# Six-stage trunk: four feed-forward blocks and two mixers with RMS normalisation

A Trainium2 kernel in Tile, and a series of changes to it. Each change is traced through the code, then its result is given.

Six row tiles of activations stay in SBUF while `run` passes them through four feed-forward stages and two mixers, each fed by a norm object that transposes normalised rows into `big` tiles. Weights come from one generator: `fetch` loads them into `raw` tiles and splits them into high and low F32R halves in `whl` tiles, and `take` hands them out in stream order. Three feed-forward stages use `ffn_fast`, which builds each gate and up block from seven half-size products over the seven operands in `B` that `NormS.keep` writes. While the last `rows` or `out_pass` of a stage finishes each row tile, the next norm already works on it in `before` and `after`. Dependencies on tiles and the slot counts of `raw` (6), `big` (7), `whl` (8) and `ps` (8) order the engines.

## The inputs

The reference program's inputs, by name, type and shape:

~~~text
x_prompt: float32 [1, 512, 1024]
x_sample: float32 [1, 256, 1024]
norm_ffn: float32 [2, 2, 1024]
w_ffn_gate: float32 [2, 2, 1024, 2816]
w_ffn_up: float32 [2, 2, 1024, 2816]
w_ffn_down: float32 [2, 2, 2816, 1024]
norm_mix: float32 [2, 1024]
w_in_even: float32 [1, 1024, 2048]
s5_lam_re: float32 [1, 2, 32, 64]
s5_lam_im: float32 [1, 2, 32, 64]
s5_log_dt: float32 [1, 2, 32]
s5_b_re: float32 [1, 2, 32, 64, 16]
s5_b_im: float32 [1, 2, 32, 64, 16]
s5_c_re: float32 [1, 2, 32, 16, 64]
s5_c_im: float32 [1, 2, 32, 16, 64]
s5_d: float32 [1, 512]
s5_w_glu: float32 [1, 512, 512]
s5_b_glu: float32 [1, 512]
na_rpb: float32 [1, 8, 15, 31]
w_out_even: float32 [1, 1024, 1024]
w_in_odd: float32 [1, 1024, 1536]
gqa_sink: float32 [1, 16]
w_out_odd: float32 [1, 1024, 1024]
t5_table: float32 [32, 16]
norm_final: float32 [1024]
~~~

## The kernel

This version passes the check below. Parts that the changes do not touch are left out, as marked.

~~~python
import math
from collections import deque
from contextlib import ExitStack
import numpy as np
import concourse.bass as bass
import concourse.tile as tile
from concourse import mybir
from concourse.masks import make_identity
F32 = mybir.dt.float32
F32R = mybir.dt.float32r
I32 = mybir.dt.int32
AF = mybir.ActivationFunctionType
ALU = mybir.AluOpType
PSUM = bass.MemoryType.PSUM
DRAM = bass.MemoryType.DRAM
P = 128
DM = 1024
KM = DM // P
NP, NS = 512, 256
NT = NP + NS
DFF = 2816
NF = DFF // P
EPS = 1e-6
NEG = -1e30
GW = 64
RP, RS = NP // GW, NS // GW
CH = 8
NCH = NT // CH
NCP = NP // CH
G = 32
TILES = [4, 5, 0, 1, 2, 3]
MAGIC = 12582912.0
NA_Q = [(0, 128, 0, 256), (128, 128, 64, 256), (256, 128, 192, 256), (384, 128, 256, 256),
        (512, 128, 512, 160), (640, 128, 608, 160)]
NA_V = [(0, 128), (128, 128), (64, 128), (192, 128), (320, 128), (256, 128), (384, 128),
        (512, 128), (640, 32), (608, 128), (736, 32)]
NA_CH = [(0, 1), (2, 3), (3, 4), (5, 6), (7, 8), (9, 10)]
class Trunk:
    def __init__(self, ctx, tc, a, y_p, y_s):
        self.tc, self.nc, self.a, self.y_p, self.y_s = tc, tc.nc, a, y_p, y_s
        nc = self.nc
        self.cp = ctx.enter_context(tc.tile_pool(name="cp", bufs=1))
        self.xp = ctx.enter_context(tc.tile_pool(name="xp", bufs=1))
        self.wp = ctx.enter_context(tc.tile_pool(name="wp", bufs=1))
        self.pp = ctx.enter_context(tc.tile_pool(name="pp", bufs=8, space=PSUM))
        self.dp = ctx.enter_context(tc.tile_pool(name="dp", bufs=1, space=DRAM))
        self.ident = self.cp.tile([P, P], F32, name="ident")
        make_identity(nc, self.ident)
        warm = self.cp.tile([P, 1], F32, name="warm")
        nc.vector.memset(warm, 1.0)
        nc.scalar.activation(warm, warm, AF.Sqrt)
        self.x = [self.xp.tile([P, DM], F32, name=f"x{t}", tag=f"x{t}") for t in range(6)]
        self.queue = deque()
        self.look = 4
        self.stream = self.weights()
    def ps(self):
        return self.pp.tile([P, 512], F32, tag="ps", name="ps")
    def raw(self, src=None):
        r = self.wp.tile([P, 1024], F32, tag="raw", name="raw", bufs=6)
        if src is not None:
            self.nc.sync.dma_start(r, src)
        return r
    def big(self, shape, dt=F32, name="big"):
        return self.wp.tile(shape, dt, tag="big", name=name, bufs=7)
    def split(self, hl, lo, src):
        nc = self.nc
        nc.scalar.copy(hl, src)
        nc.vector.tensor_sub(lo, src, hl.bitcast(F32))
    def part(self, src):
        w = self.wp.tile([P, 2, 512], F32R, tag="whl", name="whl", bufs=8)
        self.split(w[:, 0], w[:, 1], src)
        return w
    def weights(self):
        v = self.nc.vector
        def block(n, *at):
            r = self.raw(self.a[n][at])
            for e in range(2):
                yield (n, *at, e), self.part(r[:, e * 512 : (e + 1) * 512])
        def down(q, b):
            for c in (2 * b, 2 * b + 1):
                yield from block("w_down", q, c)
        def plain(q):
            for b in range(NF // 2):
                for c in (2 * b, 2 * b + 1):
                    for n in ("w_gate", "w_up"):
                        yield from block(n, q, c)
                if b:
                    yield from down(q, b - 1)
            yield from down(q, NF // 2 - 1)
        def quad(n, q, b, cut=False):
            r1 = self.raw(self.a[n][q, 2 * b])
            a11, a12 = r1[:, :512], r1[:, 512:]
            k = lambda z: (n, q, b, z)
            yield k("11"), self.part(a11)
            if cut:
                yield k("12"), self.part(a12)
            r2 = self.raw(self.a[n][q, 2 * b + 1])
            a21, a22 = r2[:, :512], r2[:, 512:]
            s1, s2 = (self.wp.tile([P, 512], F32, tag="st", name="st", bufs=2) for _ in range(2))
            v.tensor_add(s1, a21, a22)
            v.tensor_sub(s2, s1, a11)
            yield k("s2"), self.part(s2)
            yield k("s1"), self.part(s1)
            v.tensor_sub(a21, a11, a21)
            yield k("s3"), self.part(a21)
            if not cut:
                yield k("12"), self.part(a12)
            v.tensor_sub(a12, a12, s2)
            yield k("s4"), self.part(a12)
            yield k("22"), self.part(a22)
        def fast(q):
            g, u = (quad(n, q, 0, True) for n in ("w_gate", "w_up"))
            for z in (g, u):
                yield next(z)
                yield next(z)
            yield from g
            yield from u
            for b in range(1, NF // 2):
                yield from quad("w_gate", q, b)
                yield from down(q, b - 1)
                yield from quad("w_up", q, b)
            yield from down(q, NF // 2 - 1)
        def out(n, kb, half):
            for e in range(2):
                yield from block(n, half, 2 * kb + e)
        yield from plain(0)
        for f in [0, 1, 2, 3] + [4 + e + h for h in range(4) for e in (8, 0, 4)]:
            yield from block("w_in_even", f)
        yield from out("w_out_even", 1, 0)
        for f in range(2):
            yield from block("s5_wg", f)
        for kb, half in ((1, 1), (0, 0), (0, 1)):
            yield from out("w_out_even", kb, half)
        yield from fast(1)
        yield from fast(2)
# ... lines 136 to 139 left out
        for f in range(8):
            yield from block("w_in_odd", f)
        for kb, half in ((0, 0), (0, 1), (1, 0), (1, 1)):
            yield from out("w_out_odd", kb, half)
        yield from fast(3)
    def fetch(self, n):
        while len(self.queue) < n:
            w = next(self.stream, None)
            if w is None:
                return
            self.queue.append(w)
    def take(self, *key):
        self.fetch(1)
        k, w = self.queue.popleft()
        assert k == key, (k, key)
        self.fetch(self.look)
        return w
    def norm_half(self, t, out):
        ss = self.cp.tile([P, 4], F32, tag="ss", name="ss", bufs=6)
        self.nc.scalar.activation(out[:, 0:512], self.x[t][:, 0:512], AF.Square, accum_out=ss[:, 0:1])
        self.nc.gpsimd.tensor_scalar(ss[:, 1:2], ss[:, 0:1], 1.0 / DM, EPS, ALU.mult, ALU.add)
        return ss
    def norm_rows(self, t, gb, out, ss, parts=1):
        nc = self.nc
        nc.scalar.activation(out[:, 512:1024], self.x[t][:, 512:1024], AF.Square, accum_out=ss[:, 2:3])
        nc.scalar.activation(ss[:, 3:4], ss[:, 2:3], AF.Sqrt, bias=ss[:, 1:2], scale=1.0 / DM)
        nc.vector.reciprocal(ss[:, 0:1], ss[:, 3:4])
        for e in range(parts):
            c = slice(e * DM // parts, (e + 1) * DM // parts)
            nc.vector.scalar_tensor_tensor(out[:, c], self.x[t][:, c], ss[:, 0:1], gb[:, c], ALU.mult, ALU.mult)
    def gain(self, row):
        gb = self.raw()
        self.nc.sync.dma_start(gb, row.partition_broadcast(P))
        return gb
    def ffn(self, q, norm, tail, extra=None):
        nc = self.nc
        hn = norm.hn
        with ExitStack() as ctx:
            fp = ctx.enter_context(self.tc.tile_pool(name=f"ffn{q}", bufs=1))
            pend = None
            for b in range(NF // 2):
                hs = []
                for c in (2 * b, 2 * b + 1):
                    wg, wu = ([self.take(n, q, c, e) for e in range(2)] for n in ("w_gate", "w_up"))
                    s, g, u = self.ps(), self.ps(), self.ps()
                    h = fp.tile([P, NT], F32, tag="h", name="h", bufs=2)
                    hl = fp.tile([P, 2, NT], F32R, tag="hl", name="hl", bufs=4)
# ... lines 187 to 190 left out
                    if c == 0:
                        norm.finish()
                    self.gemm(g, wg, hn, 0, NP)
                    self.gemm(u, wu, hn, 0, NP)
# ... lines 195 to 200 left out
                if b:
                    self.rows(*pend)
                pend = ([[z[:, i] for i in range(2)] for z in hs], q, b, {t: t for t in TILES})
            self.rows(*pend, tail())
    def gemm(self, o, w, act, k0, n, kk=range(KM), last=KM - 1):
        for k in kk:
            for j, i in ((0, 0), (0, 1), (1, 0)):
                self.nc.tensor.matmul(o, w[k // 4][:, j, k % 4 * P : (k % 4 + 1) * P], act[i][k // 4][:, k % 4, k0 : k0 + n],
                                      start=k == 0 and (j, i) == (0, 0), stop=k == last and (j, i) == (1, 0))
    def ffn_fast(self, q, norm, tail):
        nc = self.nc
        v = nc.vector
        B = norm.B
        H = NT // 2
        with ExitStack() as ctx:
            fp = ctx.enter_context(self.tc.tile_pool(name=f"ffn{q}", bufs=1))
            def ct():
                return fp.tile([P, H], F32, tag="ct", name="ct", bufs=10)
            def prod(o, w, z, first):
                for k in range(4):
                    for j, i in ((0, 0), (0, 1), (1, 0)):
                        nc.tensor.matmul(o, w[:, j, k * P : (k + 1) * P], B[z][:, i, k], start=first and k == 0 and (j, i) == (0, 0),
                                         stop=k == 3 and (j, i) == (1, 0), skip_group_check=True)
            def quad(n, b, use):
                bank = {}
                def get(z):
                    return self.take(n, q, b, z)
                def p1():
                    bank[1] = self.ps()[:, :H]
                    prod(bank[1], get("11"), "11", True)
                    bank["p1"] = ct()
                    nc.scalar.copy(bank["p1"], bank[1])
                def p2():
                    prod(bank[1], get("12"), "21", False)
                    use(0, 0, bank[1])
                def p6():
                    bank[2] = self.ps()[:, :H]
                    prod(bank[2], get("s2"), "t2", True)
                    bank["u2"] = ct()
                    v.tensor_add(bank["u2"], bank[2], bank["p1"])
                def p5():
                    bank[3] = self.ps()[:, :H]
                    prod(bank[3], get("s1"), "t1", True)
                    bank["r5"] = ct()
                    nc.scalar.copy(bank["r5"], bank[3])
                def p7():
                    prod(bank[2], get("s3"), "t3", False)
                    u3 = bank["u3"] = ct()
                    v.tensor_add(u3, bank[2], bank["p1"])
                    v.tensor_add(u3, u3, bank["r5"])
                    use(1, 1, u3)
                def p3():
                    prod(bank[3], get("s4"), "22", False)
                    u2 = bank["u2"]
                    v.tensor_add(u2, bank[3], u2)
                    use(0, 1, u2)
                def p4():
                    prod(bank[2], get("22"), "t4", False)
                    p1 = bank["p1"]
                    v.tensor_add(p1, bank[2], p1)
                    use(1, 0, p1)
                return (p1, p2, p6, p5, p7, p3, p4) if b == 0 else (p1, p6, p5, p7, p2, p3, p4)
            def pair(b):
                h = fp.tile([P, 2, NT], F32, tag="h", name="h", bufs=1)
                hl = fp.tile([P, 2, 2, NT], F32R, tag="hl", name="hl", bufs=1)
                at = lambda f, t: h[:, f, t * H : (t + 1) * H]
                def gate(f, t, z):
                    nc.scalar.activation(at(f, t), z, AF.Silu)
                def up(f, t, z):
                    v.tensor_mul(at(f, t), z, at(f, t))
                    self.split(hl[:, f, 0, t * H : (t + 1) * H], hl[:, f, 1, t * H : (t + 1) * H], at(f, t))
                return quad("w_gate", b, gate), quad("w_up", b, up), [[hl[:, f, i] for i in range(2)] for f in range(2)]
            pos = {t: n for n, t in enumerate((4, 5, 0, 1, 2, 3))}
            g, u, hs = pair(0)
            for s in (*g[:2], *u[:2]):
                s()
            norm.finish()
            self.look = 4
            for s in (*g[2:], *u[2:]):
                s()
            for b in range(1, NF // 2):
                pend = hs, q, b - 1, pos
                g, u, hs = pair(b)
                for s in g:
                    s()
                self.rows(*pend)
                for s in u:
                    s()
            self.rows(hs, q, NF // 2 - 1, pos, tail())
    def rows(self, hs, q, b, pos, tail=None):
        nc = self.nc
        wd = [[self.take("w_down", q, c, e) for e in range(2)] for c in (2 * b, 2 * b + 1)]
        for t in tail.order if tail else TILES:
            for half in range(2):
                o = self.ps()
                for n, (h, w) in enumerate(zip(hs, wd)):
                    for j, i in ((0, 0), (1, 0), (0, 1)):
                        nc.tensor.matmul(o, h[i][:, pos[t] * P : (pos[t] + 1) * P], w[half][:, j],
                                         start=n == 0 and (j, i) == (0, 0), stop=n == len(hs) - 1 and (j, i) == (0, 1))
                xs = self.x[t][:, half * 512 : (half + 1) * 512]
                nc.vector.scalar_tensor_tensor(xs, o, 0.5, xs, ALU.mult, ALU.add)
                if tail and half == 0:
                    tail.before(t)
            if tail:
                tail.after(t)
    def out_pass(self, name, kb, half, act, tail=None):
        nc = self.nc
        st = {}
        def step(n):
            if not st:
                st["t"] = tail and tail()
                st["w"] = [self.take(name, half, 2 * kb + e // 2, e % 2) for e in range(4)]
            t = (st["t"].order if tail else TILES)[n]
            o = self.ps()
            m = 0
            for k in range(4):
                for j, i in ((0, 0), (1, 0), (0, 1)):
                    nc.tensor.matmul(o, act(i, k)[:, t * P : (t + 1) * P], st["w"][k][:, j], start=m == 0, stop=m == 11)
                    m += 1
            xs = self.x[t][:, half * 512 : (half + 1) * 512]
            nc.vector.tensor_add(xs, o, xs)
            if tail:
                st["t"].before(t)
                st["t"].after(t)
        return [lambda n=n: step(n) for n in range(6)]
    def fgemm(self, f, hn, evac, norm=None, kk=KM):
        st = {}
        def part(n, k0, m, ks):
            if not st:
                st["w"] = [self.take(*z) for z in f]
            if ks[0] == 0:
                st["o"] = self.ps()[:, 0:m]
            self.gemm(st["o"], st["w"], hn, k0, m, ks, kk - 1)
            if ks[-1] == kk - 1:
                evac(st["o"], k0, m)
            if n == 0 and norm:
                norm.finish()
        h = kk // 2
        return [lambda: part(0, NP, NS, range(kk)), lambda: part(1, 0, NP, range(h)), lambda: part(2, 0, NP, range(h, kk))]
    def s5_matrices(self):
# ... lines 341 to 343 left out
        self.W1d = self.dp.tile([P, G, 2 * P], F32, name="W1d")
        self.W2d = self.dp.tile([P, G, 2 * P], F32, name="W2d")
        self.Ed = self.dp.tile([G, 32, 240], F32, name="Ed")
        self.Md = self.dp.tile([P, G, P], F32, name="Md")
        self.a8r = cp.tile([P, 2, 2, 16, 2], F32, name="a8r")
        self.a8i = cp.tile([P, 2, 2, 16, 2], F32, name="a8i")
        room = [[self.big([P, 3072], name=f"s5m{i}"), 0] for i in range(3)]
        def sm(shape=(P, G)):
            n = math.prod(shape[1:])
            r = next(r for r in room if r[1] + n <= 3072)
            z = r[0][: shape[0], r[1] : r[1] + n]
            r[1] += n
            names = " ".join("abcd"[: len(shape) - 1])
            return z.rearrange(f"p ({names}) -> p {names}", **{c: d for c, d in zip("abcd", shape[1:])}) if len(shape) > 2 else z
        yield
        prm = sm((P, 3, G))
# ... lines 360 to 386 left out
        exp(mag, zr)
        t, k, r, r2, sn, cs = sm(), sm(), sm(), sm(), sm(), sm()
        v.tensor_scalar(t, th, 1.0 / math.pi, MAGIC, ALU.mult, ALU.add)
        v.tensor_scalar(k, t, MAGIC, None, ALU.subtract)
# ... lines 391 to 395 left out
        v.scalar_tensor_tensor(r, k, -pc, r, ALU.mult, ALU.add)
        v.tensor_mul(r2, r, r)
        sc = [(-1) ** n / math.factorial(2 * n + 1) for n in range(8)]
        cc = [(-1) ** n / math.factorial(2 * n) for n in range(9)]
        v.tensor_scalar(sn, r2, sc[7], None, ALU.mult)
        for n in range(6, 0, -1):
            v.scalar_tensor_tensor(sn, sn, sc[n], r2, ALU.add, ALU.mult)
        v.scalar_tensor_tensor(sn, sn, 1.0, r, ALU.add, ALU.mult)
        v.tensor_scalar(cs, r2, cc[8], None, ALU.mult)
        for n in range(7, 0, -1):
            v.scalar_tensor_tensor(cs, cs, cc[n], r2, ALU.add, ALU.mult)
        v.tensor_scalar(cs, cs, 1.0, None, ALU.add)
        for f in (sn, cs):
# ... lines 409 to 431 left out
        v.memset(bb[:, :, G, :], 0.0)
        tmp = self.raw()[:, :512].rearrange("p (g c) -> p g c", c=16)
        crb, cib = (z.unsqueeze(2).to_broadcast([P, G, 16]) for z in (cr, ci))
        v.tensor_mul(tmp, b[:, 1], cib)
        v.tensor_mul(bb[:, 0, :G], b[:, 0], crb)
        v.tensor_sub(bb[:, 0, :G], bb[:, 0, :G], tmp)
        tmp2 = self.raw()[:, :512].rearrange("p (g c) -> p g c", c=16)
        v.tensor_mul(tmp2, b[:, 0], cib)
        v.tensor_mul(bb[:, 1, :G], b[:, 1], crb)
# ... lines 441 to 515 left out
    def mixer0(self, norm, tail):
        nc, a = self.nc, self.a
        hn, big = norm.hn, self.big
        Ud = self.dp.tile([CH, G // 8, P, NCH], F32, name="Ud")
        Yd = self.dp.tile([CH, G // 8, P, NCH], F32, name="Yd")
        with ExitStack() as ctx:
            mp = ctx.enter_context(self.tc.tile_pool(name="mix0", bufs=1))
            def row(dt=F32, name="row"):
                return mp.tile([P, NT], dt, tag="row", name=name, bufs=8)
            uT = big([P, 4, CH, NCH], name="uT")
            for f in range(4):
                def evac(o, k0, n, f=f):
                    c0 = k0 // CH
                    nc.scalar.copy(uT[:, f, :, c0 : c0 + n // CH].rearrange("p t n -> p n t"), o.rearrange("p (n t) -> p n t", t=CH))
                weave(self.fgemm(two("w_in_even", f), hn, evac, norm if f == 0 else None))
                nc.sync.dma_start(Ud[:, f].rearrange("t p n -> p t n"), uT[:, f])
            U = big([P, G, NCH], name="U")
# ... lines 533 to 535 left out
            def qkv(h):
                z = {}
                def one(e):
                    def evac(o, k0, n):
                        if e not in z:
                            z[e] = self.raw()[:, :NT] if e == 2 else row(name=("q", "k")[e])
                        r = RP if k0 == 0 else RS
                        nc.scalar.activation(z[e][:, k0 : k0 + n].rearrange("p (c r) -> p r c", r=r), o.rearrange("p (r c) -> p r c", r=r),
                                             AF.Copy, scale=GQ if e == 0 else 1.0)
                    return self.fgemm(two("w_in_even", 4 + 4 * e + h), hn, evac)
                def turn():
                    vt = [row(name="vt").rearrange("p (b n) -> p b n", n=P) for _ in range(2)]
                    for e, b in enumerate(range(0, len(NA_V), 3)):
                        pt = self.ps()[:, : 3 * P].rearrange("p (b n) -> p b n", n=P)
                        blk = NA_V[b : b + 3]
                        for c, (k0, nk) in enumerate(blk):
                            nc.tensor.transpose(pt[:nk, c], z[2][:, k0 : k0 + nk], self.ident)
                        o = vt[e // 2][:, e % 2 * 3 : e % 2 * 3 + len(blk)]
                        if all(nk == P for _, nk in blk):
                            nc.scalar.copy(o, pt)
                        else:
                            for c, (_, nk) in enumerate(blk):
                                nc.scalar.copy(o[:nk, c], pt[:nk, c])
                    qs[h] = z[0], z[1], [vt[c // 6][:, c % 6] for c in range(len(NA_V))]
                return one(2) + one(0) + one(1) + [turn]
            def na(h):
                ps, os = {}, {}
                def scores(t):
# ... lines 564 to 568 left out
                    p = mp.tile([P, 2, 256], F32, tag="nap", name="nap", bufs=2)
                    st = mp.tile([P, 6], F32, tag="nast", name="nast", bufs=4)
# ... lines 571 to 582 left out
                def turn(t):
                    p, nk = ps[t], NA_Q[t][3]
                    pt = self.ps().rearrange("p (e j n) -> p e j n", e=2, j=2)
                    pv = mp.tile([P, 2, 2, P], F32, tag="napt", name="napt", bufs=2)
                    for e in range(2):
                        for j in range(2):
                            m = min(P, nk - j * P)
                            nc.tensor.transpose(pt[:m, e, j], p[:, e, j * P : j * P + m], self.ident)
                    if nk == 256:
                        nc.scalar.copy(pv, pt)
                    else:
                        nc.scalar.copy(pv[:, :, 0], pt[:, :, 0])
                        nc.scalar.copy(pv[: nk - P, :, 1], pt[: nk - P, :, 1])
                    ps[t] = pv
# ... lines 597 to 621 left out
            S = []
# ... lines 623 to 638 left out
            def scan(i):
                n = 2 if i < NCH - NCP - 1 else 1
                at = lambda z, j: z[:, :, :, j : j + (n - 1) * NCP + 1 : NCP]
                t1 = [mp.tile([P, 2, 16, 2], F32, tag=f"t1{h}", name="t1", bufs=1)[:, :, :, :n] for h in range(2)]
                t2 = [mp.tile([P, 2, 16, 2], F32, tag=f"t2{h}", name="t2", bufs=1)[:, :, :, :n] for h in range(2)]
                eng = (nc.vector, nc.gpsimd)
                for h in range(2):
                    eng[h].tensor_mul(t1[h], at(S[h], i), self.a8r[:, h, :, :, :n])
                    eng[h].tensor_mul(t2[h], at(S[h][:, ::-1], i), self.a8i[:, h, :, :, :n])
                    eng[h].tensor_add(t1[h], t1[h], at(S[h], i + 1))
                    eng[h].tensor_add(at(S[h], i + 1), t1[h], t2[h])
            mts = {}
            def outputs(b):
                if b % 8 == 0:
                    mts[0] = self.raw(self.Md[:, b : b + 8].rearrange("p g n -> p (g n)"))
                w2 = self.raw(self.W2d[:, b : b + 4].rearrange("p g n -> p (g n)"))
                Sh, gb = S[b // 16], b % 16
                s2 = self.raw()[:, : 8 * NCH].rearrange("p (r g n) -> p r g n", r=2, g=4)
                nc.scalar.copy(s2[0:64], Sh[0:64, :, gb : gb + 4])
                nc.vector.tensor_copy(s2[64:P, :, :, 0:NCP], Sh[64:P, :, gb : gb + 4, NCP - 1 :: -1])
                nc.vector.tensor_copy(s2[64:P, :, :, NCP:NCH], Sh[64:P, :, gb : gb + 4, NCH - 1 : NCP - 1 : -1])
                o = self.ps()[:, 0 : 4 * NCH].rearrange("p (g n) -> p g n", g=4)
                for e in range(4):
                    nc.tensor.matmul(o[:, e], mts[0][:, (b % 8 + e) * P : (b % 8 + e + 1) * P], U[:, b + e], start=True, stop=False)
                    for r in range(2):
                        nc.tensor.matmul(o[:, e], w2[:, e * 256 + r * P : e * 256 + (r + 1) * P], s2[:, r, e], start=False, stop=r == 1)
                nc.scalar.copy(U[:, b : b + 4], o)
            q0 = qkv(0)
# ... lines 667 to 673 left out
            def part(h):
                z = qs[h][0]
                for z0, n, r in ((0, NP, RP), (NP, NS, RS)):
                    src = z[:, z0 : z0 + n].rearrange("p (c r) -> p r c", r=r)
                    hi, lo = (w[:, h, z0 : z0 + n].rearrange("p (r c) -> p r c", r=r) for w in ob)
                    self.split(hi, lo, src)
            cs = [lambda b=b: outputs(b) for b in range(0, G, 4)]
            def send(e):
                for t in range(CH):
                    nc.sync.dma_start(Yd[t, 2 * e : 2 * e + 2].rearrange("i (g c) n -> c (i g) n", c=16),
                                      U[t * 16 : (t + 1) * 16, 16 * e : 16 * e + 16])
# ... lines 685 to 694 left out
            bg = mp.tile([P, 4], F32, tag="bg", name="bg")
# ... lines 696 to 698 left out
            def gate(f):
                ya = {}
                def evac(o, k0, n):
                    if not ya:
                        ya[0] = self.raw()[:, :NT]
                    sg = ya[0][:, k0 : k0 + n]
                    nc.scalar.activation(sg, o, AF.Sigmoid, bias=bg[:, f : f + 1])
                    nc.vector.tensor_mul(sg, sg, g[:, f, k0 : k0 + n])
                    self.split(yl[0][f][:, k0 : k0 + n], yl[1][f][:, k0 : k0 + n], sg)
                return self.fgemm([("s5_wg", f // 2, f % 2)], [[z] for z in gl], evac, None, 4)
# ... lines 709 to 713 left out
    def mixer1(self, norm, tail):
        nc, a = self.nc, self.a
        hn = norm.hn
        with ExitStack() as ctx:
            mp = ctx.enter_context(self.tc.tile_pool(name="mix1", bufs=1))
            sk = mp.tile([P, 2, 16], F32, name="sk", tag="sk")
            nc.sync.dma_start(sk[:, 0], a["gqa_sink"])
            nc.vector.tensor_scalar(sk[:, 1], sk[:, 0], -1.0, None, ALU.mult)
            kT = mp.tile([P, 2, NT], F32, name="kT", tag="kT")
            qT = [self.big([P, 4, NT], name=f"qT{m}") for m in range(2)]
            V = mp.tile([P, 6, 256], F32, name="V", tag="V")
            def block(f, out, scale, norm=None):
                def evac(o, k0, n):
                    nc.scalar.activation(out[:, k0 : k0 + n], o, AF.Copy, scale=scale)
                return self.fgemm(two("w_in_odd", f), hn, evac, norm)
            blocks = []
            for t0, nb in ((4, 2), (0, 4)):
# ... lines 731 to 733 left out
            def att(m, store):
                bias, pend, pts = [], {}, []
                def scores(u):
                    (t, kt, nk, c0), par = blocks[u // 2], u % 2
# ... lines 738 to 741 left out
                    st = mp.tile([P, 20], F32, tag="st", name="st", bufs=4)
                    mn, sm, es, rv, tm = (st[:, 4 * e : 4 * e + 4] for e in range(5))
                    r = slice(par * 64, par * 64 + 64)
                    ps = []
                    hh = (2 * m + par) * 4
                    for h2 in range(2):
                        p = mp.tile([P, 2, 384], F32, tag="p", name="p", bufs=4)
                        for e in range(2):
                            h = 2 * h2 + e
                            s = self.ps()
                            nc.tensor.matmul(s[:, :n], qT[m][r, h, t * P : (t + 1) * P], kT[r, m, kt * P : kt * P + n], start=True, stop=True)
                            nc.vector.tensor_tensor_reduce(p[:, e, :n], s[:, :n], bias[0][:, par * 4 + h, c0 : c0 + n], -1.0,
                                                           sk[:, 1, hh + h : hh + h + 1], ALU.add, ALU.min, mn[:, h : h + 1])
# ... lines 755 to 760 left out
                    for h in range(4):
                        z = ps[h // 2][:, h % 2, :n]
                        nc.vector.tensor_scalar(z, z, rv[:, h : h + 1], None, ALU.mult)
                    pend[u] = ps
                def values(u):
                    (t, kt, nk, c0), par = blocks[u // 2], u % 2
                    ps = pend.pop(u)
                    out = []
                    for j in range(nk):
# ... lines 770 to 772 left out
                        z = mp.tile([P, 512], F32, tag="pt", name="pt", bufs=6)
# ... lines 774 to 784 left out
                    store(t, o.rearrange("p (h n) -> p h n", h=4))
                n = 2 * len(blocks)
                out = [lambda: scores(0)]
                for u in range(n):
# ... lines 789 to 792 left out
            for m in range(2):
                weave(block(8 + m, kT[:, m], 1.0, norm if m == 0 else None))
            wv = [self.take("w_v_odd", e, c) for e in range(2) for c in range(2)]
            for t in TILES:
                o = self.ps()[:, 0:256]
# ... lines 798 to 804 left out
            def keep(t, o):
                nc.scalar.copy(qT[0][:, :, t * P : (t + 1) * P], o)
# ... lines 807 to 810 left out
            def store(t, o):
                self.split(*(w[:, :, t * P : (t + 1) * P] for w in ob[1]), o)
            act = [lambda i, k, m=m: ob[m][i][:, k] for m in range(2)]
            weave([s for half in range(2) for s in self.out_pass("w_out_odd", 0, half, act[0])], att(1, store))
            weave(self.out_pass("w_out_odd", 1, 0, act[1]))
            weave(self.out_pass("w_out_odd", 1, 1, act[1], tail))
    def run(self, upto=99):
        nc, a = self.nc, self.a
        rows = [("norm_ffn", 0), ("norm_mix", 0), ("norm_ffn", 1), ("norm_ffn", 2), ("norm_mix", 1), ("norm_ffn", 3)][:upto]
        def load(t):
            src = a["x_prompt"][t * P : (t + 1) * P, :] if t < 4 else a["x_sample"][(t - 4) * P : (t - 3) * P, :]
            nc.sync.dma_start(self.x[t], src)
        fast = (2, 3, 5)
        def make(k):
            if k == len(rows):
                return NormOut(self, a["norm_final"][0])
            return (NormS if k in fast else NormT)(self, a[rows[k][0]][rows[k][1]])
        load(4)
        self.norm = make(0)
        load(5)
        self.fetch(4)
        for t in range(4):
            load(t)
        for t in TILES:
            self.norm.before(t)
            self.norm.after(t)
        def tail(k):
            def first_use():
                self.norm = make(k)
                return self.norm
            return first_use
        stages = [lambda n, t: self.ffn(0, n, t, self.s5_matrices()), self.mixer0, lambda n, t: self.ffn_fast(1, n, t),
                  lambda n, t: self.ffn_fast(2, n, t), self.mixer1, lambda n, t: self.ffn_fast(3, n, t)]
        for k, s in enumerate(stages[:upto]):
            s(self.norm, tail(k + 1))
def weave(main, *sides):
    done = [0] * len(sides)
    for i, m in enumerate(main):
        m()
        for k, s in enumerate(sides):
            while done[k] < round((i + 1) * len(s) / len(main)):
                s[done[k]]()
                done[k] += 1
def two(n, f):
    return [(n, f, e) for e in range(2)]
class NormOut:
    order = TILES
    def __init__(self, k, row):
        self.k, self.gb = k, k.gain(row)
    def before(self, t):
        self.o = self.k.raw()
        self.ss = self.k.norm_half(t, self.o)
    def after(self, t):
        k, o = self.k, self.o
        k.norm_rows(t, self.gb, o, self.ss, 2)
        dst = k.y_p[t * P : (t + 1) * P, :] if t < 4 else k.y_s[(t - 4) * P : (t - 3) * P, :]
        for e in range(2):
            c = slice(e * 512, (e + 1) * 512)
            k.nc.sync.dma_start(dst[:, c], o[:, c])
class NormT:
    order = TILES
    late = 2
    def __init__(self, k, row):
        self.k, self.gb = k, k.gain(row)
        self.pend = []
        self.room()
    def room(self):
        self.hn = [[self.k.big([P, 4, NT], F32R, name=f"hn{i}{h}") for h in range(2)] for i in range(2)]
    def before(self, t):
        self.xs = self.k.raw()
        self.ss = self.k.norm_half(t, self.xs)
    def after(self, t):
        self.k.norm_rows(t, self.gb, self.xs, self.ss)
        self.pend.append((t, self.xs))
        if len(self.pend) > self.late:
            self.turn()
    def turn(self):
        k = self.k
        t, xs = self.pend.pop(0)
        pts = [k.ps() for _ in range(2)]
        for b in range(2):
            for c in range(4):
                k.nc.tensor.transpose(pts[b][:, c * P : (c + 1) * P], xs[:, (4 * b + c) * P : (4 * b + c + 1) * P], k.ident)
        self.keep(t, *(z.rearrange("p (c n) -> p c n", c=4) for z in pts))
    def keep(self, t, *pts):
        for b in range(2):
            self.k.split(*(h[b][:, :, t * P : (t + 1) * P] for h in self.hn), pts[b])
    def finish(self):
        while self.pend:
            self.turn()
class NormS(NormT):
    order = [4, 1, 5, 2, 0, 3]
    late = 1
    def room(self):
        self.k.look = 2
        self.B = {z: self.k.big([P, 2, 4, NT // 2], F32R, name=f"b{z}") for z in ("11", "21", "22", "t1", "t2", "t4", "t3")}
    def put(self, z, n, src):
        self.k.split(*(self.B[z][:, i, :, n * P : (n + 1) * P] for i in range(2)), src)
    def keep(self, t, b1, b2):
        k, v = self.k, self.k.nc.vector
        m = self.order.index(t)
        n = m // 2
        if m % 2 == 0:
            self.A, self.C = (k.raw().rearrange("p (h c n) -> p h c n", h=2, c=4) for _ in range(2))
            self.put("11", n, b1)
            self.put("21", n, b2)
            k.nc.scalar.copy(self.A[:, 0], b1)
            k.nc.scalar.copy(self.C[:, 1], b2)
            return
        t1, t2, t3, t4 = self.A[:, 0], self.A[:, 1], self.C[:, 0], self.C[:, 1]
        k.nc.scalar.copy(t3, b1)
        v.tensor_sub(t1, b1, t1)
        v.tensor_sub(t2, b2, t1)
        v.tensor_sub(t4, t4, t2)
        v.tensor_sub(t3, b2, t3)
        self.put("22", n, b2)
        for z, s in (("t1", t1), ("t2", t2), ("t4", t4), ("t3", t3)):
            self.put(z, n, s)
GQ = 0.125
def _t5_bucket(rel):
    half, exact = 16, 8
    n = np.abs(rel)
    nf = np.maximum(n, 1).astype(np.float32)
    large = exact + (np.log(nf / np.float32(exact)) / np.float32(math.log(128 / exact)) * np.float32(half - exact)).astype(np.int32)
    large = np.minimum(large, half - 1)
    return np.where(rel > 0, half, 0) + np.where(n < exact, n, large)
def _na_index(t):
    q0, nq, k0, nk = NA_Q[t]
    r, b = (RP, 0) if t < 4 else (RS, NP)
    qi, ki = np.arange(q0 - b, q0 - b + nq)[:, None], np.arange(k0 - b, k0 - b + nk)[None, :]
    qc, qr, kc, kr = qi // r, qi % r, ki // r, ki % r
    c0 = np.clip(qc - 8, 0, GW - 16)
    ok = (kc >= c0) & (kc < c0 + 16)
    return np.where(ok, (kr - qr + 7) * 31 + (kc - qc + 15), 15 * 31)
def _layout(i):
# ... lines 946 to 970 left out
    o["s5_eye"] = c(np.tile(np.concatenate([np.eye(16, dtype=f), np.zeros((16, 16), f)]), (2, 1)))
    o["s5_wg"] = c(fm(i["s5_w_glu"][0], 4).reshape(2, 2, P, 512).transpose(0, 2, 1, 3)).reshape(2, P, 1024)
    o["s5_bg"] = c(i["s5_b_glu"][0].reshape(4, P).T)
    rpb = np.concatenate([i["na_rpb"][0].reshape(8, 15 * 31), np.full((8, 1), NEG, f)], axis=1)
    take = lambda t: rpb[:, _na_index(t)].reshape(4, 2, P, -1).transpose(0, 2, 1, 3)
    o["na_bp"] = c(np.stack([take(t) for t in range(4)], axis=1))
    o["na_bs"] = c(np.stack([take(t) for t in range(4, 6)], axis=1))
    rel = np.arange(384)[None, :] - P - np.arange(P)[:, None]
    idx = np.where(np.abs(rel) <= 128, _t5_bucket(rel), 32)
# ... lines 980 to 983 left out
def kernel(**inputs):
    import concourse.bacc as _bacc
    from concourse.bass_utils import run_bass_kernel_spmd as _run
    arrays = _layout({k: np.asarray(v) for k, v in inputs.items()})
    nc = _bacc.Bacc("TRN2", target_bir_lowering=False, num_devices=1)
    aps = {k: nc.dram_tensor(f"in_{k}", z.shape, mybir.dt.from_np(z.dtype), kind="ExternalInput").ap() for k, z in arrays.items()}
    y_p = nc.dram_tensor("y_p", (NP, DM), F32, kind="ExternalOutput").ap()
    y_s = nc.dram_tensor("y_s", (NS, DM), F32, kind="ExternalOutput").ap()
# ... lines 992 to 997 left out
~~~

## The check

Each version is built for the chip and then run in the instruction-level simulator with its race detector on. The run must end, and the outputs must be finite and agree with the reference within bounds. A version can fail by a data race (a PSUM bank conflict among them), a semaphore race, a deadlock, NaN or inf, wrong values, a read of memory that it has not written, or a refusal by the build. The simulator fills memory that was never written with NaN and refuses most reads of bytes that still belong to an earlier tile. Tile gives a tile its slot at its first write; tiles of one tag take their slots in the order in which the code first writes them, while other ready work may be reordered; a deadlock over slots is found when the kernel is built.

## Change 1, to the kernel above

~~~diff
--- before.py
+++ after.py
@@ -51,7 +51,6 @@
         nc.scalar.activation(warm, warm, AF.Sqrt)
         self.x = [self.xp.tile([P, DM], F32, name=f"x{t}", tag=f"x{t}") for t in range(6)]
         self.queue = deque()
-        self.look = 4
         self.stream = self.weights()
     def ps(self):
         return self.pp.tile([P, 512], F32, tag="ps", name="ps")
@@ -88,14 +87,12 @@
                     yield from down(q, b - 1)
             yield from down(q, NF // 2 - 1)
         def quad(n, q, b, cut=False):
-            r1 = self.raw(self.a[n][q, 2 * b])
-            a11, a12 = r1[:, :512], r1[:, 512:]
+            r1, r2 = (self.raw(self.a[n][q, c]) for c in (2 * b, 2 * b + 1))
+            a11, a12, a21, a22 = r1[:, :512], r1[:, 512:], r2[:, :512], r2[:, 512:]
             k = lambda z: (n, q, b, z)
             yield k("11"), self.part(a11)
             if cut:
                 yield k("12"), self.part(a12)
-            r2 = self.raw(self.a[n][q, 2 * b + 1])
-            a21, a22 = r2[:, :512], r2[:, 512:]
             s1, s2 = (self.wp.tile([P, 512], F32, tag="st", name="st", bufs=2) for _ in range(2))
             v.tensor_add(s1, a21, a22)
             v.tensor_sub(s2, s1, a11)
@@ -152,7 +149,7 @@
         self.fetch(1)
         k, w = self.queue.popleft()
         assert k == key, (k, key)
-        self.fetch(self.look)
+        self.fetch(4)
         return w
     def norm_half(self, t, out):
         ss = self.cp.tile([P, 4], F32, tag="ss", name="ss", bufs=6)
@@ -216,7 +213,7 @@
             fp = ctx.enter_context(self.tc.tile_pool(name=f"ffn{q}", bufs=1))
             def ct():
                 return fp.tile([P, H], F32, tag="ct", name="ct", bufs=10)
-            def prod(o, w, z, first):
+            def prod(o, w, z, first, last=True):
                 for k in range(4):
                     for j, i in ((0, 0), (0, 1), (1, 0)):
                         nc.tensor.matmul(o, w[:, j, k * P : (k + 1) * P], B[z][:, i, k], start=first and k == 0 and (j, i) == (0, 0),
@@ -227,7 +224,7 @@
                     return self.take(n, q, b, z)
                 def p1():
                     bank[1] = self.ps()[:, :H]
-                    prod(bank[1], get("11"), "11", True)
+                    prod(bank[1], get("11"), "11", True, False)
                     bank["p1"] = ct()
                     nc.scalar.copy(bank["p1"], bank[1])
                 def p2():
@@ -235,16 +232,16 @@
                     use(0, 0, bank[1])
                 def p6():
                     bank[2] = self.ps()[:, :H]
-                    prod(bank[2], get("s2"), "t2", True)
+                    prod(bank[2], get("s2"), "t2", True, False)
                     bank["u2"] = ct()
                     v.tensor_add(bank["u2"], bank[2], bank["p1"])
                 def p5():
                     bank[3] = self.ps()[:, :H]
-                    prod(bank[3], get("s1"), "t1", True)
+                    prod(bank[3], get("s1"), "t1", True, False)
                     bank["r5"] = ct()
                     nc.scalar.copy(bank["r5"], bank[3])
                 def p7():
-                    prod(bank[2], get("s3"), "t3", False)
+                    prod(bank[2], get("s3"), "t3", False, False)
                     u3 = bank["u3"] = ct()
                     v.tensor_add(u3, bank[2], bank["p1"])
                     v.tensor_add(u3, u3, bank["r5"])
@@ -272,10 +269,10 @@
                 return quad("w_gate", b, gate), quad("w_up", b, up), [[hl[:, f, i] for i in range(2)] for f in range(2)]
             pos = {t: n for n, t in enumerate((4, 5, 0, 1, 2, 3))}
             g, u, hs = pair(0)
+            norm.turn()
             for s in (*g[:2], *u[:2]):
                 s()
             norm.finish()
-            self.look = 4
             for s in (*g[2:], *u[2:]):
                 s()
             for b in range(1, NF // 2):
@@ -308,8 +305,8 @@
         st = {}
         def step(n):
             if not st:
+                st["w"] = [self.take(name, half, 2 * kb + e // 2, e % 2) for e in range(4)]
                 st["t"] = tail and tail()
-                st["w"] = [self.take(name, half, 2 * kb + e // 2, e % 2) for e in range(4)]
             t = (st["t"].order if tail else TILES)[n]
             o = self.ps()
             m = 0
@@ -869,7 +866,6 @@
             k.nc.sync.dma_start(dst[:, c], o[:, c])
 class NormT:
     order = TILES
-    late = 2
     def __init__(self, k, row):
         self.k, self.gb = k, k.gain(row)
         self.pend = []
@@ -882,7 +878,7 @@
     def after(self, t):
         self.k.norm_rows(t, self.gb, self.xs, self.ss)
         self.pend.append((t, self.xs))
-        if len(self.pend) > self.late:
+        if len(self.pend) > 2:
             self.turn()
     def turn(self):
         k = self.k
@@ -900,9 +896,7 @@
             self.turn()
 class NormS(NormT):
     order = [4, 1, 5, 2, 0, 3]
-    late = 1
     def room(self):
-        self.k.look = 2
         self.B = {z: self.k.big([P, 2, 4, NT // 2], F32R, name=f"b{z}") for z in ("11", "21", "22", "t1", "t2", "t4", "t3")}
     def put(self, z, n, src):
         self.k.split(*(self.B[z][:, i, :, n * P : (n + 1) * P] for i in range(2)), src)
~~~

The change makes `quad` load `r1` and `r2` together up front, fixes the prefetch at four, holds two tiles pending in `NormS`, adds `norm.turn()`, takes weights before `tail()` in `out_pass`, and adds an unused `last`. Two things are to be checked: whether six `raw` slots can serve both quads' loads beside `gb`, `xs`, `A` and `C`, and whether `B["11"]` and `B["21"]` are complete before `p1` and `p2`.

With four keys queued, the last `rows` or `out_pass` pulls `r1` and `r2` of both quads. With `gb` that fills five of six `raw` slots, and `whl` is full: four taken weights plus parts `11` and `12` of each quad. The sixth slot serves one `xs` after another, since its transposes need no further slots but two of `ps`. Three transposed tiles hold six of eight `ps` slots, so the last row tile's products still run and free four `whl` slots. Those admit `s2`, `s1`, `s3` and `s4` of gate, and `s4` is the last read of its `r1`. `A` takes the third `xs` slot and `C` that of `r1`; the next `keep` frees both for tiles 2 and 0, whose transposes make room for the next pair.

`after` turns tiles 4, 1, 5 and 2. `norm.turn()` then turns tile 0, where `m` is 4 and `n` is 2, so `put` writes columns 256 to 383 of `B["11"]` and `B["21"]`. Tiles 4 and 5 wrote the other 256. All 384 columns stand ahead of `p1` and `p2`, and `norm.finish()` turns tile 3 before `p6`. Nothing reads `last`.

Verdict: it passes the check.

Result: the version passed the check.

## Change 2, on top of change 1

~~~diff
--- before.py
+++ after.py
@@ -93,6 +93,8 @@
             yield k("11"), self.part(a11)
             if cut:
                 yield k("12"), self.part(a12)
+            r2 = self.raw(self.a[n][q, 2 * b + 1])
+            a21, a22 = r2[:, :512], r2[:, 512:]
             s1, s2 = (self.wp.tile([P, 512], F32, tag="st", name="st", bufs=2) for _ in range(2))
             v.tensor_add(s1, a21, a22)
             v.tensor_sub(s2, s1, a11)
@@ -213,7 +215,7 @@
             fp = ctx.enter_context(self.tc.tile_pool(name=f"ffn{q}", bufs=1))
             def ct():
                 return fp.tile([P, H], F32, tag="ct", name="ct", bufs=10)
-            def prod(o, w, z, first, last=True):
+            def prod(o, w, z, first):
                 for k in range(4):
                     for j, i in ((0, 0), (0, 1), (1, 0)):
                         nc.tensor.matmul(o, w[:, j, k * P : (k + 1) * P], B[z][:, i, k], start=first and k == 0 and (j, i) == (0, 0),
@@ -224,7 +226,7 @@
                     return self.take(n, q, b, z)
                 def p1():
                     bank[1] = self.ps()[:, :H]
-                    prod(bank[1], get("11"), "11", True, False)
+                    prod(bank[1], get("11"), "11", True)
                     bank["p1"] = ct()
                     nc.scalar.copy(bank["p1"], bank[1])
                 def p2():
@@ -232,16 +234,16 @@
                     use(0, 0, bank[1])
                 def p6():
                     bank[2] = self.ps()[:, :H]
-                    prod(bank[2], get("s2"), "t2", True, False)
+                    prod(bank[2], get("s2"), "t2", True)
                     bank["u2"] = ct()
                     v.tensor_add(bank["u2"], bank[2], bank["p1"])
                 def p5():
                     bank[3] = self.ps()[:, :H]
-                    prod(bank[3], get("s1"), "t1", True, False)
+                    prod(bank[3], get("s1"), "t1", True)
                     bank["r5"] = ct()
                     nc.scalar.copy(bank["r5"], bank[3])
                 def p7():
-                    prod(bank[2], get("s3"), "t3", False, False)
+                    prod(bank[2], get("s3"), "t3", False)
                     u3 = bank["u3"] = ct()
                     v.tensor_add(u3, bank[2], bank["p1"])
                     v.tensor_add(u3, u3, bank["r5"])
~~~

The change loads `r2` a second time in `quad` after the early yields, rebinding `a21` and `a22` to that tile, and drops the unused `last` parameter of `prod`. Two things are to be checked: whether the first `r2`, which no instruction reads, gives its `raw` slot back, and whether the second `r2` can get a slot in write order after the `raw` tiles of `NormS`.

The early `r2` has one access, the DMA in `raw`; its views `a21` and `a22` are rebound before any instruction uses them. A release waits for a tile's accessors alone, so this slot returns when the load ends. While `NormS` fills, `gb` and the two `r1` tiles hold three of six slots, and tiles 4, 1 and 5 put their `xs` in the other three. The transposes of tiles 4 and 1 need no further slots but four of the eight of `ps`, so those two slots pass to `A` and `C`.

The second gate `r2` is first written when the `take` in gate's `p1` resumes `quad`. In the code that stands after `norm.turn()`, behind the last `A` and `C`. By then `norm_rows` has finished with `gb`; two `r1` tiles, `A`, `C` and the `xs` of tile 3 hold five slots, and `r2` gets the sixth. Up's second `r2` follows `norm.finish()`, which ends the use of three more. Both loads read row `2 * b + 1`, so `s1`, `s2` and `a21` get the same values.

Verdict: it passes the check.

Result: the version passed the check.

## Change 3, on top of change 2

~~~diff
--- before.py
+++ after.py
@@ -93,8 +93,6 @@
             yield k("11"), self.part(a11)
             if cut:
                 yield k("12"), self.part(a12)
-            r2 = self.raw(self.a[n][q, 2 * b + 1])
-            a21, a22 = r2[:, :512], r2[:, 512:]
             s1, s2 = (self.wp.tile([P, 512], F32, tag="st", name="st", bufs=2) for _ in range(2))
             v.tensor_add(s1, a21, a22)
             v.tensor_sub(s2, s1, a11)
~~~

The change removes the later load of `r2` in `quad`, so that `a21` and `a22` stay views of the tile loaded together with `r1`. Two things are to be checked: whether `raw` slots held by both quads' `r1` and `r2` leave `gb`, `xs`, `A` and `C` a satisfiable order, and whether the eight `whl` slots admit the parts whose reads release `r1`.

The `raw` writes begin with `gb` and the `r1` and `r2` of both quads (`gb` first in `rows`, last in `out_pass`), then run `xs` of tiles 4, 1 and 5, `A`, `C`, and the later tiles. Five slots are held, one is free. These three `xs` pass through it in turn, because their transposes need no further slots but two of `ps` each. `A` takes the slot after tile 5; `C` needs one more, which must come from an `r1`.

`whl` holds the four weights of the closing pass and parts `11` and `12` of gate and up, eight in all. The transposed tiles 4, 1 and 5 keep six of eight `ps` slots, so the products of tile 3, last in `order`, fit in two and free four `whl` slots. The parts `s2`, `s1`, `s3` and `s4` of gate take exactly those four. `s4` ends the reads of `a12`, and `s2` and `s3` those of `a11`, so `r1` is released and `C` is written.

`keep` for tile 1 needs no new `raw` tile and frees `A` and `C`. Those two slots serve tiles 2 and 0 and the next pair; `gb` frees a third after tile 3.

Verdict: it passes the check.

Result: the version passed the check.

## Change 4, to the kernel above

~~~diff
--- before.py
+++ after.py
@@ -88,8 +88,8 @@
                     yield from down(q, b - 1)
             yield from down(q, NF // 2 - 1)
         def quad(n, q, b, cut=False):
-            r1 = self.raw(self.a[n][q, 2 * b])
-            a11, a12 = r1[:, :512], r1[:, 512:]
+            r1, r2 = (self.raw(self.a[n][q, c]) for c in (2 * b, 2 * b + 1))
+            a11, a12, a21, a22 = r1[:, :512], r1[:, 512:], r2[:, :512], r2[:, 512:]
             k = lambda z: (n, q, b, z)
             yield k("11"), self.part(a11)
             if cut:
~~~

The change loads `r2` beside `r1` at the start of `quad`, while the later load that rebinds `r2`, `a21` and `a22` stays in place. Two things are to be checked: whether the early `r2`, which nothing reads, releases its `raw` slot so that the tiles of `NormS` still fit in six, and whether `s1`, `s2` and the in-place `a21` read only the filled second tile.

`NormS.room` sets `look` to 2 before the closing pass takes its four weights, so only gate's `11` and `12` are pulled: one `r1` and one early `r2`. The DMA write is the early tile's only accessor, so its slot is free when the load lands. With `late` at 1 the first `turn` comes in `after` of the second tile. `gb`, `r1`, two `xs`, `A` and `C` then make exactly six. The first `xs` goes after its transposes, and the second `keep` frees `A` and `C`. Up's `r1` follows only at gate's first `take`, when `gb` is free too.

Both lines that rebind `r2` and `a21, a22` stand ahead of `v.tensor_add(s1, a21, a22)`. The add and `v.tensor_sub(a21, a11, a21)` use the second tile, filled by its own DMA from row `2 * b + 1`, and `s2` reads `s1` and `a11`. At gate's second load, `r1` of both quads, the last `xs`, `A` and `C` hold five slots, leaving the sixth for it.

Verdict: it passes the check.

Result: the version passed the check.

## Change 5, on top of change 2

~~~diff
--- before.py
+++ after.py
@@ -93,8 +93,6 @@
             yield k("11"), self.part(a11)
             if cut:
                 yield k("12"), self.part(a12)
-            r2 = self.raw(self.a[n][q, 2 * b + 1])
-            a21, a22 = r2[:, :512], r2[:, 512:]
             s1, s2 = (self.wp.tile([P, 512], F32, tag="st", name="st", bufs=2) for _ in range(2))
             v.tensor_add(s1, a21, a22)
             v.tensor_sub(s2, s1, a11)
@@ -215,7 +213,7 @@
             fp = ctx.enter_context(self.tc.tile_pool(name=f"ffn{q}", bufs=1))
             def ct():
                 return fp.tile([P, H], F32, tag="ct", name="ct", bufs=10)
-            def prod(o, w, z, first):
+            def prod(o, w, z, first, last=True):
                 for k in range(4):
                     for j, i in ((0, 0), (0, 1), (1, 0)):
                         nc.tensor.matmul(o, w[:, j, k * P : (k + 1) * P], B[z][:, i, k], start=first and k == 0 and (j, i) == (0, 0),
@@ -271,7 +269,6 @@
                 return quad("w_gate", b, gate), quad("w_up", b, up), [[hl[:, f, i] for i in range(2)] for f in range(2)]
             pos = {t: n for n, t in enumerate((4, 5, 0, 1, 2, 3))}
             g, u, hs = pair(0)
-            norm.turn()
             for s in (*g[:2], *u[:2]):
                 s()
             norm.finish()
~~~

The change drops the later load of `r2` in `quad`, adds an unused `last` parameter to `prod`, and removes the `norm.turn()` call ahead of the first steps in `ffn_fast`. Two things are to be checked: whether six `raw` slots cover both quads' `r1` and `r2` beside the tiles of `NormS`, and whether every column of `B["11"]` and `B["21"]` is written before `p1` and `p2` read it.

`r1` and `r2` of both quads and `gb` hold five `raw` slots; the `xs` tiles pass through the sixth by their transposes. When the last row tile's products end, four `whl` slots admit `s2`, `s1`, `s3` and `s4` of gate, which releases its `r1` for `C`. The slots admit an order, so the build does not stop here.

`after` turns a tile only when more than two are pending: tiles 4, 1, 5 and 2 are turned, 0 and 3 stay in `pend`. Tile 0 has `m` 4 and `n` 2, so it alone writes columns 256 to 383 of `B["11"]` and `B["21"]`. Its `turn` now stands in `norm.finish()`, after `for s in (*g[:2], *u[:2])`.

Gate's `p1` multiplies by `B[z][:, i, k]`, all 384 columns. A write that comes later in the code is ordered behind this read, never before it. The last 128 columns of `B["11"]` still carry an earlier `big` tile's bytes when they are read. `B["21"]` has the same hole, met afterwards in `p2`. A chip would add stale numbers.

Verdict: it reads memory that it has not written, or goes out of bounds.

Result: the version read memory that it had not written, or went out of bounds.

~~~text
RuntimeError: Attempt to read data for sbuf tensor b11_8421 (id: 803) accessed memory that's potentially conflicting with
  - U_5322 (line 63, 
~~~

## Change 6, to the kernel above

~~~diff
--- before.py
+++ after.py
@@ -882,7 +882,7 @@
     def after(self, t):
         self.k.norm_rows(t, self.gb, self.xs, self.ss)
         self.pend.append((t, self.xs))
-        if len(self.pend) > self.late:
+        if len(self.pend) > 2:
             self.turn()
     def turn(self):
         k = self.k
@@ -900,9 +900,7 @@
             self.turn()
 class NormS(NormT):
     order = [4, 1, 5, 2, 0, 3]
-    late = 1
     def room(self):
-        self.k.look = 2
         self.B = {z: self.k.big([P, 2, 4, NT // 2], F32R, name=f"b{z}") for z in ("11", "21", "22", "t1", "t2", "t4", "t3")}
     def put(self, z, n, src):
         self.k.split(*(self.B[z][:, i, :, n * P : (n + 1) * P] for i in range(2)), src)
~~~

The change makes `after` turn a tile only when more than two are pending, for `NormS` as for `NormT`, and removes the lowering of `look` to 2 in `NormS.room`. Two things are to be checked: whether `raw` slots suffice for pending `xs`, `gb`, `A`, `C` and the deeper prefetch, and whether `B["11"]` and `B["21"]` are fully written before `p1` and `p2` run ahead of `norm.finish()`.

With `look` at 4 the closing pass pulls `11` and `12` of both quads, so two `r1` tiles and `gb` hold three of six `raw` slots; each `r2` is loaded only when its quad resumes. Tiles 4, 1 and 5 put their `xs` in the other three. Transposes of 4 and 1 free two of these for `A` and `C`, and `keep` for tile 1 frees that pair. The slots suffice.

`if len(self.pend) > 2:` turns tiles 4, 1, 5 and 2 during the six calls of `after` and leaves 0 and 3. In `order` tile 0 has index 4, so its `keep` writes `n` 2, columns 256 to 383, of `B["11"]` and `B["21"]`. `ffn_fast` runs `for s in (*g[:2], *u[:2])` first and `norm.finish()` after it.

Gate's `p1` reads all 384 columns of `B["11"]` when only 256 have been written. No dependency holds it back, since the missing `put` comes later in the code and must follow the read. The last 128 columns are bytes of the `big` slot's earlier tile, which the simulator refuses; a chip would sum stale values. `p2` would meet the same gap in `B["21"]`.

Verdict: it reads memory that it has not written, or goes out of bounds.

Result: the version read memory that it had not written, or went out of bounds.

~~~text
RuntimeError: Attempt to read data for sbuf tensor b11_8401 (id: 795) accessed memory that's potentially conflicting with
  - U_5322 (line 64, 
~~~
